# A change to a kernel

A Trainium2 kernel in raw Bass for eight cores. Each change is traced through the code before it is run; then its result is given, and at the end why.

## The inputs

From the reference program:

~~~python
D_MODEL = 1024
BATCH = 16
SEQ = 2048
DEPTH = 1
D_FF = 2816
N_HEADS = 8
QK_NOPE_DIM = 64
QK_ROPE_DIM = 32
QK_HEAD_DIM = QK_NOPE_DIM + QK_ROPE_DIM
V_HEAD_DIM = 64
Q_LORA_RANK = 384
KV_LORA_RANK = 256
CONV_DIM = 1024
CONV_WIDTH = 3
ROPE_THETA = 10000.0
Q_BLOCK = 128
NORM_EPS = 1e-6
ATTN_OUT_DIM = N_HEADS * V_HEAD_DIM
N_BRANCHES = 2
IN_SIZES = (Q_LORA_RANK, KV_LORA_RANK, QK_ROPE_DIM, CONV_DIM, CONV_DIM, CONV_DIM, D_MODEL, D_MODEL)
IN_DIM = sum(IN_SIZES)
IN_SPLITS = tuple(int(s) for s in np.cumsum(IN_SIZES)[:-1])
kernel_name = "hybrid_mla_shortconv_macaron_block"
def setup_inputs(seed: int = 0) -> dict:
    key = jax.random.key(seed)
    ks = jax.random.split(key, 32)
    def w(k, shape, fan_in):
        return jax.random.normal(k, shape, jnp.float32) * fan_in ** -0.5
    def gain(k, n):
        return 1.0 + 0.02 * jax.random.normal(k, (n,), jnp.float32)
    positions = jnp.broadcast_to(jnp.arange(SEQ, dtype=jnp.int32)[None, :], (BATCH, SEQ))
    return {
        "x": jax.random.normal(ks[0], (BATCH, SEQ, D_MODEL), jnp.float32),
        "positions": positions,
        "ffn1_norm": gain(ks[1], D_MODEL),
        "ffn1_w_gate": w(ks[2], (D_MODEL, D_FF), D_MODEL),
        "ffn1_w_up": w(ks[3], (D_MODEL, D_FF), D_MODEL),
        "ffn1_w_down": w(ks[4], (D_FF, D_MODEL), D_FF),
        "mix_norm": gain(ks[5], D_MODEL),
        "w_in": w(ks[6], (D_MODEL, IN_DIM), D_MODEL),
        "gate_bias": 0.01 * jax.random.normal(ks[7], (N_BRANCHES * D_MODEL,), jnp.float32),
        "q_a_norm": gain(ks[8], Q_LORA_RANK),
        "w_uq": w(ks[9], (Q_LORA_RANK, N_HEADS * QK_HEAD_DIM), Q_LORA_RANK),
        "kv_a_norm": gain(ks[10], KV_LORA_RANK),
        "w_uk": w(ks[11], (KV_LORA_RANK, N_HEADS * QK_NOPE_DIM), KV_LORA_RANK),
        "w_uv": w(ks[12], (KV_LORA_RANK, N_HEADS * V_HEAD_DIM), KV_LORA_RANK),
        "q_head_norm": gain(ks[13], QK_HEAD_DIM),
        "k_head_norm": gain(ks[14], QK_HEAD_DIM),
        "w_proj_attn": w(ks[15], (ATTN_OUT_DIM, D_MODEL), ATTN_OUT_DIM),
        "conv_w": w(ks[16], (CONV_WIDTH, CONV_DIM), CONV_WIDTH),
        "w_proj_conv": w(ks[17], (CONV_DIM, D_MODEL), CONV_DIM),
        "w_out": w(ks[18], (D_MODEL, D_MODEL), D_MODEL),
        "ffn2_norm": gain(ks[19], D_MODEL),
        "ffn2_w_gate": w(ks[20], (D_MODEL, D_FF), D_MODEL),
        "ffn2_w_up": w(ks[21], (D_MODEL, D_FF), D_MODEL),
        "ffn2_w_down": w(ks[22], (D_FF, D_MODEL), D_FF),
    }
~~~

## The kernel

This version passes the check below. Parts that the changes do not touch are left out, as marked.

~~~python
import math
import numpy as np
import concourse.bass as bass
import concourse.mybir as mybir
from concourse.bass_utils import run_bass_kernel_spmd
F32 = mybir.dt.float32
BF16 = mybir.dt.bfloat16
I32 = mybir.dt.int32
AF = mybir.ActivationFunctionType
ALU = mybir.AluOpType
AX = mybir.AxisListType
NCORES = 8
S = 2048
D = 1024
DFF = 2816
NH = 8
# ... lines 17 to 19 left out
TOK = 4096
G = 512
TPG = G // 128
NG = TOK // G
GPS = S // G
NTILE = TOK // 128
NFC = DFF // 128
NSB = TOK // 1024
# ... lines 28 to 32 left out
P_GKH = 152
P_TRI = 248
P_ID = 376
P_G0 = 504
NPAR = 512
# ... lines 38 to 46 stand in the diff
        self.w = None
# ... lines 48 to 55 stand in the diff
        self.ops = []
# ... lines 57 to 63 stand in the diff
            self.deps.append(d)
        return d
    def close(self):
        for d in self.deps:
# ... lines 68 to 78 left out
    def _flat(lst):
        out = []
        for d in lst:
            if isinstance(d, (list, tuple)):
                out.extend(Sched._flat(d))
            else:
                out.append(d)
        return out
    def op(self, eng, fns, cost, reads=(), writes=(), key=None, sem=None, byt=0, after=(), lat=0.0):
        o = Op()
        o.eng = eng
        o.fns = fns if isinstance(fns, list) else [fns]
# ... lines 91 to 98 stand in the diff
            if d.one:
                for q in d.r:
                    if q.eng != eng:
                        deps[q.n] = q
        for d in writes:
            for x in [d] + (d.al or []):
                if x.w is not None:
                    deps[x.w.n] = x.w
                for q in x.r:
                    deps[q.n] = q
        for q in after:
            deps[q.n] = q
        if sem is not None:
            q = self.last_on.get(sem)
            if q is not None:
                deps[q.n] = q
            self.last_on[sem] = o
        o.deps = list(deps.values())
        o.succ = []
        for q in o.deps:
            q.succ.append(o)
        for d in writes:
            d.w, d.r = o, []
        for d in reads:
            if not any(d is w_ for w_ in writes):
# ... lines 124 to 131 stand in the diff
        at = [0.0] * len(self.ops)
        seq = {e: [] for e in engs}
        ev = []
        for o in self.ops:
            if not o.deps:
# ... lines 137 to 142 stand in the diff
            t, kind, n = _pop(import_heap)
            if kind == 0:
                o = self.ops[n]
                _push(ready[o.eng], (o.key, n))
# ... lines 147 to 157 stand in the diff
                dma_free = max(dma_free, t + o.cost + 1.3) + o.byt / 300e3
                fin = dma_free + 0.7 + o.lat
            else:
# ... lines 161 to 166 stand in the diff
                gap = 0.12
                if q.eng == "pe":
                    gap = 0.0 if e == "pe" and o.sem is None else 0.3
                elif e == "pe":
# ... lines 171 to 178 left out
    def emit(self, end_sems):
        nc = self.nc
        hs = {e: nc.alloc_semaphore("e_" + e) for e in ("pe", "act", "dve", "pool")}
        for s_ in self.last_on:
            hs[s_] = nc.alloc_semaphore("d_" + s_)
# ... lines 184 to 191 left out
        every.sort(key=lambda o: o.st)
# ... lines 193 to 195 left out
        left = len(self.ops)
        while left:
            moved = False
            for e, lst in self.seq.items():
                while ptr[e] < len(lst) and all(q.n in done for q in lst[ptr[e]].deps):
# ... lines 201 to 205 left out
                    for q in sorted(o.deps, key=lambda q: -q.fin):
                        if q.eng == e == "pe" and q.sem is None:
                            continue
                        sn = q.sem or q.eng
# ... lines 210 to 217 left out
                    sn = o.sem or e
                    inc = 16 * len(o.fns) if o.sem else 1
# ... lines 220 to 225 left out
        for s_ in end_sems:
            prog["sp"].append((0, hs[s_], cnt[s_]))
        def run(e, lst):
            for it in lst:
                if it[0] == 0:
                    e.wait_ge(it[1], it[2])
                    continue
                o, h = it[1], it[2]
                if o.sem:
                    for f in o.fns:
                        f(e).then_inc(h, 16)
                else:
                    for f in o.fns[:-1]:
                        f(e)
                    o.fns[-1](e).then_inc(h, 1)
# ... lines 241 to 256 left out
def _push(h, x):
    h.append(x)
    i = len(h) - 1
    while i > 0:
        p = (i - 1) >> 1
        if h[p] <= x:
            break
        h[i] = h[p]
        i = p
    h[i] = x
def _pop(h):
    top = h[0]
    x = h.pop()
    n = len(h)
    if n:
        i = 0
        while True:
            c = 2 * i + 1
            if c >= n:
                break
            if c + 1 < n and h[c + 1] < h[c]:
                c += 1
            if x <= h[c]:
                break
            h[i] = h[c]
            i = c
        h[i] = x
    return top
# ... lines 285 to 297 left out
    for hf in range(2):
# ... lines 299 to 310 left out
def pack_weights(inp):
    f32 = np.float32
    def kt(w):
        w = np.asarray(w, f32)
        K, N = w.shape
# ... lines 316 to 330 left out
        lo, hi = c * 128, (c + 1) * 128
# ... lines 332 to 335 left out
    for hf in range(2):
# ... lines 337 to 346 left out
    par = np.zeros((128, NPAR), f32)
# ... lines 348 to 364 left out
def c_mm(*cols):
    return sum(max(n, 60) / 2400.0 + 0.0025 for n in cols)
def c_act(n, ptr=0):
    return 0.19 + 0.093 * ptr + n * 0.000833
def c_dve(n, rate=1.0):
    return (n / rate + 140) / 960.0
# ... lines 371 to 374 left out
def build_program():
    nc = bass.Bass("TRN2", target_bir_lowering=False)
    OFF, WTOT = plan_offsets()
    W2LO = OFF["lat"][0]
    W2TOT = WTOT - W2LO
    x_d = nc.dram_tensor("x", [TOK, D], F32, kind="ExternalInput").ap()
    pos_d = nc.dram_tensor("pos", [128, NTILE], I32, kind="ExternalInput").ap()
    par_d = nc.dram_tensor("par", [128, NPAR], F32, kind="ExternalInput").ap()
    gn_d = nc.dram_tensor("gn", [128, 3712], F32, kind="ExternalInput").ap()
    ws_d = nc.dram_tensor("ws", [128, WTOT], F32, kind="ExternalInput").ap()
    out_d = nc.dram_tensor("out", [TOK, D], F32, kind="ExternalOutput").ap()
    x1_d = nc.dram_tensor("x1", [TOK, D], F32, kind="Internal").ap()
    x2_d = nc.dram_tensor("x2", [TOK, D], F32, kind="Internal").ap()
# ... lines 388 to 390 left out
    w2_d = nc.dram_tensor("w2", [128, W2TOT], BF16, kind="Internal").ap()
    sc = Sched(nc)
# ... lines 393 to 408 left out
        buf = object()
# ... lines 410 to 413 left out
    par, mk = sb("par_sb", [128, P_TRI], F32)
# ... lines 415 to 425 left out
    latg, mk = sb("latg", [128, 640], F32)
# ... lines 427 to 430 left out
    d_negM = mk()
    mh, mk = sb("mh", [128, 16], F32)
    d_mh = mk()
    hb, mk = sb("hb", [128, 16], F32)
# ... lines 435 to 486 left out
    xn, d_xn = [], []
# ... lines 488 to 504 left out
    wl, mk = sb("wl", [128, 8, 672], BF16)
# ... lines 506 to 508 left out
    latn, mk = sb("latn", [128, 640], BF16)
    d_latn = mk()
    ssl, mk = sb("ssl", [128, 2, 4], F32)
    d_ssl = [mk(f"{i}", 16 * i, 16 * i + 16) for i in range(2)]
    rl, mk = sb("rl", [128, 2, 4], F32)
# ... lines 514 to 520 left out
    krb, mk = sb("krb", [128, 2, 32], F32)
# ... lines 522 to 529 left out
    hM, d_hM = [], []
# ... lines 531 to 536 left out
    qg, mk = sb("qg", [128, 768], F32)
    d_qg = mk()
    SQ, mk = sb("SQ", [128, 768], F32)
    d_SQ = mk()
# ... lines 541 to 544 left out
    ltT, d_ltT = [], []
# ... lines 546 to 551 left out
    kf, mk = sb("kf", [128, NH, 128], BF16)
    d_kf = mk()
    QT, d_QT = [], []
# ... lines 555 to 560 left out
    KT, d_KT, Vc, d_V = [], [], [], []
# ... lines 562 to 571 left out
    pt, d_pt = [], []
# ... lines 573 to 576 left out
    rec, mk = sb("rec", [128, G], F32)
    d_rec = [mk("0"), mk("1")]
    atT, d_at = [], []
# ... lines 580 to 586 left out
    ub, d_ub, zb, d_zb = [], [], [], []
# ... lines 588 to 601 left out
    cvT, mk = sb("cvT", [128, 8, G], BF16)
# ... lines 603 to 605 left out
    d_mg = [mk(f"{c}", c * 1024, c * 1024 + 1024) for c in range(8)]
    tg, d_tg = [], []
# ... lines 608 to 611 left out
    xm, d_xm = [], []
# ... lines 613 to 620 left out
    d_par0 = mk()
    idb, mk = sb("idb", [128, 128], BF16)
    d_id = mk()
# ... lines 624 to 629 left out
    tI, mk = sb("tI", [128, NTILE, 16], I32)
    d_tI = mk()
    pos_t, mk = sb("pos_sb", [128, NTILE], I32)
    d_pos = mk()
# ... lines 634 to 643 stand in the diff
    d_hm = [sc.dep(f"hm_{t}") for t in range(NTILE)]
    d_h2 = [sc.dep(f"h2_{t}") for t in range(NTILE)]
    d_w1 = [sc.dep(f"w1_{c}") for c in range(NFC)]
    sc.close()
    cnt = {"bk": 0, "gu": 0, "st": 0, "xin": 0, "xr": 0, "rng": 0, "sg": 0, "tg": 0, "pt": 0, "S": 0, "O": 0, "D": 0, "xm": 0}
    def nxt(k, n):
        v = cnt[k] % n
        cnt[k] += 1
        return v
    def dma(eng, sem, fn, byt, reads=(), writes=(), after=(), key=None, tr=False):
        cost = 0.6 if eng == "pool" else 1.4 if tr else 0.5
        return op(eng, fn, cost, reads, writes, key=key, sem=sem, byt=byt, after=after, lat=1.0 if tr else 0.0)
    def wload(eng, sem, name, dst, wr, lo=0, hi=None, key=None, after=()):
        o, f = OFF[name]
        hi = f if hi is None else hi
        return dma(eng, sem, lambda e: e.dma_start(out=dst, in_=ws_d[:, o + lo:o + hi]), 128 * (hi - lo) * 4,
                   writes=wr, key=key, after=after)
    d_w2 = {}
    def w2load(sem, name, dst, wr, lo=0, hi=None, key=None):
        o, f = OFF[name]
        hi = f if hi is None else hi
        a, b = o + lo - W2LO, o + hi - W2LO
        rd = [d for (x, y), d in d_w2.items() if x < b and a < y]
        return dma("pool", sem, lambda e: e.dma_start(out=dst, in_=w2_d[:, a:b]), 128 * (hi - lo) * 2,
                   reads=rd, writes=wr, key=key)
    def rsqrt(dst, d_dst, src, d_src, n, mul, key=None):
# ... lines 670 to 673 left out
    def norm(src, d_src, gain, d_gain, dst, d_dst, key=None):
# ... lines 675 to 686 left out
    sc.key = 250.0
# ... lines 688 to 724 left out
    def late(marks):
        dma("sp", "set4", lambda e: e.dma_start(out=latg[:], in_=gn_d[:, 3072:3712]), 327680, writes=[d_latg], after=[marks[0]])
        dma("sp", "set5", lambda e: e.dma_start(out=gain1[:], in_=gn_d[:, 1024:2048]), 524288, writes=[d_gain1], after=[marks[0]])
        dma("sp", "set6", lambda e: e.dma_start(out=gain2[:], in_=gn_d[:, 2048:3072]), 524288, writes=[d_gain2], after=[marks[0]])
    def ffn(f, base):
        F = FF[f]
# ... lines 731 to 736 stand in the diff
            tt = t
            src, d_src = (xin[t], [d_xin[t]]) if t < 3 else (xr[0], d_xr[0])
            i = t % NXI
            xls.append(dma("sp", f"x0_{t}", lambda e: e.dma_start(out=src[:], in_=x_d[t * 128:(t + 1) * 128, :]), 524288, writes=[d_src]))
            n = nxt("st", NST)
            ss_, rr_ = st_ss[:, n:n + 1], st_rr[:, n:n + 1]
            op("act", lambda e: e.activation(out=xn[i][:], in_=src[:], func=AF.Square, accum_out=ss_),
               c_act(1024) + 0.15, [d_src], [d_xn[i], d_ss[n]])
# ... lines 745 to 757 stand in the diff
                g = 2 * s + j
                sl = g % 3
                if f == 0:
                    for tt in range(TPG):
# ... lines 762 to 768 left out
                        xls.append(dma("sp", f"x0_{t}" if t < 6 else f"xin{i}", lambda e, t=t, src=src: e.dma_start(
                            out=src[:], in_=x_d[t * 128:(t + 1) * 128, :]), 524288, writes=[d_src],
                            after=[xls[t - 2]] if t in (4, 5) else []))
                        norm(src, d_src, gain0, d_gain0, xn[i], d_xn[i])
                        dma("sp", f"xn{i}", lambda e, sl=sl, tt=tt, i=i: e.dma_start_transpose(
                            out=hT[sl][:, :, tt * 128:(tt + 1) * 128], in_=xn[i][:]), 400000, tr=True,
                            reads=[d_xn[i]], writes=[d_hT[sl][tt]])
                else:
                    key(k0 - 50 + j * 4)
                    dma("sp", f"h2T{sl}", lambda e, g=g, sl=sl: e.dma_start_transpose(
                        out=hT[sl][:], in_=h2_d[g * G:(g + 1) * G, :]), 1600000, tr=True,
                        reads=d_h2[g * TPG:(g + 1) * TPG], writes=d_hT[sl])
            for c in range(NFC):
# ... lines 782 to 786 left out
                elif f == 0:
                    dma("pool", f"gu{i}", lambda e, c=c, flat=flat: e.dma_start(out=flat, in_=w1_d[c]), 524288,
                        reads=[d_w1[c]], writes=[d_gu[i]])
# ... lines 790 to 792 left out
                if s == 0 and (c in (4, 7, 10, 13, 16, 19)):
# ... lines 794 to 798 left out
                    if f == 0:
                        wload("pool", f"wd{kk}", "0wd", dst, d_wd[ka:kb_], ka * 1024, kb_ * 1024, after=[marks[c - 4]])
                    else:
                        w2load(f"wd{kk}", "1wd", dst, d_wd[ka:kb_], ka * 1024, kb_ * 1024)
# ... lines 803 to 819 stand in the diff
                    dma("act", f"w1s{c % 4}", lambda e, c=c, flat=flat: e.dma_start(out=w1_d[c], in_=flat), 524288,
# ... lines 821 to 827 stand in the diff
                key(k0 + 300 + tt * 10)
                i = nxt("xr", 3)
                src, rd = (x_d, []) if f == 0 else (x2_d, [d_x2[t]])
                aft = [marks[s * NFC + min(NFC - 1, 14 + tt)]]
# ... lines 832 to 845 stand in the diff
                    q = t % 2
                    norm(xr[i], d_xr[i], gain1, d_gain1, ho[q], d_ho[q])
                    dma("sp", f"hms{q}", lambda e, t=t, q=q: e.dma_start(out=hm_d[t * 128:(t + 1) * 128, :], in_=ho[q][:]),
                        262144, reads=[d_ho[q]], writes=[d_hm[t]])
                else:
                    dma("sp", f"out{i}", lambda e, t=t, i=i: e.dma_start(out=out_d[t * 128:(t + 1) * 128, :], in_=xr[i][:]),
# ... lines 852 to 865 stand in the diff
    w2load("wl", "lat", wl[:].rearrange("p k n -> p (k n)"), [d_wl])
    w2load("wu", "uqkv", wu[:], [d_wu])
    sc.key = LB + 220
    wqv = wu[:, 0:2304].rearrange("p (k n) -> p k n", k=3)
    wkv = wu[:, 2304:4352].rearrange("p (k n) -> p k n", k=2)
# ... lines 871 to 874 left out
    def qkv(g):
        gi, sl = g % GPS, g % 2
        kb = MB + g * 100 - 160 if g else LB + 250
        sc.key = kb - 10
        dma("sp", f"hM{sl}", lambda e: e.dma_start_transpose(out=hM[sl][:], in_=hm_d[g * G:(g + 1) * G, :]), 1600000, tr=True,
            reads=d_hm[g * TPG:(g + 1) * TPG], writes=[d_hM[sl]])
        for tt in range(TPG):
            p = tt % 2
            t = g * TPG + tt
# ... lines 884 to 912 stand in the diff
            cs, sn = cosT[:, t, :], sinT[:, t, :]
            kv_ = krb[:, p, :].rearrange("p (a f) -> p a f", a=2)
            ka_, kc_ = kra[:].rearrange("p (a f) -> p a f", a=2), krc[:].rearrange("p (a f) -> p a f", a=2)
            op("pool", lambda e, kv_=kv_, ka_=ka_, cs=cs: e.tensor_tensor(out=ka_, in0=kv_, in1=cs[:, None, :].broadcast_to([128, 2, 16]),
                                                                         op=ALU.mult), c_pool(32), [d_krb[p], d_cos], [d_kra])
            op("pool", lambda e, kv_=kv_, kc_=kc_, sn=sn: e.tensor_tensor(out=kc_, in0=kv_, in1=sn[:, None, :].broadcast_to([128, 2, 16]),
                                                                         op=ALU.mult), c_pool(32), [d_krb[p], d_sin], [d_krc])
            op("pool", lambda e, p=p: e.tensor_tensor(out=kbr[:, p, 0:16], in0=kra[:, 0:16], in1=krc[:, 16:32], op=ALU.subtract),
               c_pool(16), [d_kra, d_krc], [d_kbr[p]])
# ... lines 922 to 945 stand in the diff
            op("pool", lambda e, p=p: e.tensor_scalar(out=ssh[:, p, 8:16], in0=ssh[:, p, 8:16], scalar1=ssl[:, p, 2:3], scalar2=None,
                                                      op0=ALU.add), 0.6, [d_sshk[p], d_ssl[p]], [d_sshk[p]])
            rsqrt(rh[:, p, 8:16], d_rhk[p], ssh[:, p, 8:16], d_sshk[p], 8, 1.0 / DQK)
            qv = qg[:].rearrange("p (h d) -> p h d", h=8)
# ... lines 950 to 954 left out
            op("dve", lambda e, q4=q4, b4=b4, sn=sn: e.tensor_tensor(out=b4, in0=q4, in1=sn[:, None, None, :].broadcast_to([128, 8, 2, 16]),
                                                                    op=ALU.mult), c_dve(256), [d_qg, d_sin], [d_rpb])
            op("dve", lambda e, q4=q4, a4=a4, b4=b4: e.tensor_tensor(out=q4[:, :, 0, :], in0=a4[:, :, 0, :], in1=b4[:, :, 1, :],
                                                                    op=ALU.subtract), c_dve(128), [d_rpa, d_rpb], [d_qg])
            op("dve", lambda e, q4=q4, a4=a4, b4=b4: e.tensor_tensor(out=q4[:, :, 1, :], in0=a4[:, :, 1, :], in1=b4[:, :, 0, :],
# ... lines 960 to 966 stand in the diff
                                                      in1=rh[:, p, 8:16, None].broadcast_to([128, 8, 32]), op=ALU.mult),
               c_pool(256), [d_kbr[p], d_rhk[p], d_kf], [d_kf])
            dma("sp", f"qT{g % 2}{tt}", lambda e, tt=tt: e.dma_start_transpose(
# ... lines 970 to 973 left out
    def attn(g):
        qb, ql = g % GPS, g % 2
        nkt = 4 * qb + 4
# ... lines 977 to 1049 stand in the diff
            sc.key = MB + g * 100 + 45 + c * 5
# ... lines 1051 to 1063 stand in the diff
               c_pool(512), [d_tg[two[0]], d_tg[two[1]]], [d_mg[c]])
    def outp(g):
        sc.key = MB + g * 100 + 90
        W = []
        for hf in range(2):
            W.append([wpiece(f"wo{hf}{j}") for j in range(4)])
        for tt in range(TPG):
            t = g * TPG + tt
            i = nxt("xm", 2)
            sc.key = MB + g * 100 + 91 + tt
# ... lines 1074 to 1098 stand in the diff
    return nc, WTOT, sc
_CACHE = {}
def kernel(**inputs):
    x = np.asarray(inputs["x"], np.float32)
# ... lines 1103 to 1105 left out
    nc, WTOT, sc = _CACHE["nc"]
    ws = pack_weights(inputs)
    assert ws.shape == (128, WTOT), (ws.shape, WTOT)
    par, gn = pack_params(inputs)
    in_maps = []
    for c in range(NCORES):
        xc = np.ascontiguousarray(x[2 * c:2 * c + 2].reshape(TOK, D))
# ... lines 1113 to 1117 left out
~~~

## The check

Each version is built for the chip and then run in the instruction-level simulator with its race detector on. The run must end, and the outputs must be finite and agree with the reference within bounds. A version can fail by a data race, a semaphore race, a deadlock, NaN or inf, wrong values, a read of memory that it has not written, or a refusal by the build. The simulator fills memory that was never written with NaN and refuses most reads of bytes that still belong to an earlier tile. The race detector takes semaphore waits and drains, with what follows from them, as order. Queue order serves between TensorE's matmuls and transposes, except in the row-tile case below; on another engine it does not order a compute instruction's write after an earlier compute instruction's read, whatever the distance. It also counts as data races, when nothing orders them, two engines on one PSUM bank and 32-partition quadrant, reads included; two matmuls from different row tiles of one tiling mode into one bank and quadrant; and two Pool instructions in which different Q7 cores both read or both write the same 16 partitions, the cores being counted from each operand's start partition. A wait on an engine's compute instruction covers its earlier compute instructions. Most reads of SBUF or PSUM bytes last written under another tensor's name are refused, padding included.

## Change 1, to the kernel above

~~~diff
--- before.py
+++ after.py
@@ -38,9 +38,11 @@
 RING = 8
 NGU = 7
 NXI = 3
-NO = 2
+SB = (0, 1, 2, 3, 4, 5)
+OB = (0, 1, 2, 3, 4, 5)
+DB = (0, 1, 2, 3, 4, 5)
 class Dep:
-    __slots__ = ("name", "lo", "hi", "w", "r", "al", "buf", "one")
+    __slots__ = ("name", "lo", "hi", "w", "r", "al", "buf", "one", "slot")
     def __init__(self, name, lo=0, hi=0, buf=None):
         self.name = name
         self.lo, self.hi, self.buf = lo, hi, buf
@@ -48,8 +50,22 @@
         self.r = []
         self.al = None
         self.one = False
+        self.slot = None
+class Slot:
+    __slots__ = ("cands", "idx", "n", "left", "first", "ops", "deps")
+    def __init__(self, cands, n):
+        self.cands, self.n = cands, n
+        self.idx = None
+        self.left = 0
+        self.first = None
+        self.ops = []
+        self.deps = []
+        for _ in range(n):
+            d = Dep("bank")
+            d.one, d.slot = True, self
+            self.deps.append(d)
 class Op:
-    __slots__ = ("eng", "fns", "cost", "key", "deps", "succ", "sem", "byt", "idx", "val", "clk", "n", "fin", "st", "lat")
+    __slots__ = ("slots", "alloc", "eng", "fns", "cost", "key", "deps", "succ", "sem", "byt", "idx", "val", "clk", "n", "fin", "st", "lat")
 class Sched:
     def __init__(self, nc):
         self.nc = nc
@@ -57,7 +73,12 @@
         self.deps = []
         self.sems = {}
         self.last_on = {}
+        self.slots = []
         self.key = 0.0
+    def slot(self, cands, n=1):
+        sl = Slot(cands, n)
+        self.slots.append(sl)
+        return sl
     def dep(self, name, lo=None, hi=None, buf=None):
         d = Dep(name, lo, hi, buf)
         if lo is not None:
@@ -91,8 +112,18 @@
         o.cost, o.key = cost, (self.key if key is None else key)
         o.sem, o.byt, o.lat = sem, byt, lat
         o.n = len(self.ops)
+        o.slots, o.alloc = [], None
         reads, writes = self._flat(reads), self._flat(writes)
         deps = {}
+        for d in reads + writes:
+            if d.slot is not None and d.slot not in o.slots:
+                o.slots.append(d.slot)
+                d.slot.left += 1
+                d.slot.ops.append(o)
+                if d.slot.first is None:
+                    d.slot.first = o
+                    assert o.alloc is None and eng == "pe"
+                    o.alloc = d.slot
         for d in reads:
             if d.w is not None:
                 deps[d.w.n] = d.w
@@ -124,8 +155,15 @@
                 d.r.append(o)
         self.ops.append(o)
         return o
+    def users(self, *deps):
+        out = []
+        for d in self._flat(deps):
+            for x in [d] + (d.al or []):
+                out += ([x.w] if x.w is not None else []) + x.r
+        return out
     def order(self):
         engs = ("pe", "act", "dve", "pool", "sp")
+        sl_no = {id(sl): i for i, sl in enumerate(self.slots)}
         ready = {e: [] for e in engs}
         free = {e: 0.0 for e in engs}
         need = [len(o.deps) for o in self.ops]
@@ -137,6 +175,8 @@
                 ev.append((0.0, 0, o.n))
         ev.sort()
         dma_free = 0.0
+        owner = [None] * 8
+        last = [[] for _ in range(8)]
         import_heap = ev
         n_done = 0
         while import_heap:
@@ -147,11 +187,37 @@
                 if free[o.eng] <= t:
                     _push(import_heap, (t, 1, engs.index(o.eng)))
                 continue
+            if kind == 2:
+                sl = self.slots[n]
+                for b in range(sl.idx, sl.idx + sl.n):
+                    owner[b] = None
+                    last[b] = sl.ops
+                _push(import_heap, (t, 1, 0))
+                continue
             e = engs[n]
             if free[e] > t or not ready[e]:
                 continue
-            _, m = _pop(ready[e])
-            o = self.ops[m]
+            back, o = [], None
+            while ready[e]:
+                it = _pop(ready[e])
+                o = self.ops[it[1]]
+                if o.alloc is None:
+                    break
+                sl = o.alloc
+                ok = [b for b in sl.cands if all(owner[b + q] is None for q in range(sl.n))]
+                if ok:
+                    b = min(ok, key=lambda b: max([q.fin for x in range(sl.n) for q in last[b + x]] or [0.0]))
+                    sl.idx = b
+                    for q in range(sl.n):
+                        owner[b + q] = sl
+                        o.deps += [x for x in last[b + q] if x not in o.deps]
+                    break
+                back.append(it)
+                o = None
+            for it in back:
+                _push(ready[e], it)
+            if o is None:
+                continue
             o.st = t
             free[e] = t + o.cost
             if o.sem is not None:
@@ -161,6 +227,10 @@
                 fin = t + o.cost + o.lat
             o.fin = fin
             seq[e].append(o)
+            for sl in o.slots:
+                sl.left -= 1
+                if not sl.left:
+                    _push(import_heap, (max(x.fin for x in sl.ops) + 0.25, 2, sl_no[id(sl)]))
             n_done += 1
             _push(import_heap, (free[e], 1, n))
             for q in o.succ:
@@ -634,10 +704,8 @@
     posf, mk = sb("posf", [128, NTILE], F32)
     d_posf = mk()
     pb = [nc.alloc_psum_tensor(f"pb{i}", [128, 1024], F32) for i in range(4)]
-    d_bk = [sc.dep(f"bank{i}") for i in range(8)]
-    for d in d_bk:
-        d.one = True
-    def bank(i):
+    def bank(sl, h=0):
+        i = sl.idx + h
         return pb[i // 2][:, (i % 2) * 512:(i % 2) * 512 + 512]
     d_x1 = [sc.dep(f"x1_{t}") for t in range(NTILE)]
     d_x2 = [sc.dep(f"x2_{t}") for t in range(NTILE)]
@@ -731,6 +799,10 @@
         gu, d_gu, hT, d_hT, sg, d_sg = F["gu"], F["d_gu"], F["hT"], F["d_hT"], F["sg"], F["d_sg"]
         actT, d_act, wd, d_wd, xr, d_xr = F["actT"], F["d_act"], F["wd"], F["d_wd"], F["xr"], F["d_xr"]
         marks, xls = [], []
+        def fb(s, down=False):
+            if f == 0 and s == NSB - 1 and down:
+                return sc.slot(range(4))
+            return sc.slot(range(8))
         def key(v):
             sc.key = base + v
         def first(t):
@@ -745,13 +817,13 @@
             rsqrt(rr_, d_rr[n], ss_, d_ss[n], 1, 1.0 / D)
             op("dve", lambda e: e.tensor_scalar(out=xn[i][:], in0=src[:], scalar1=rr_, scalar2=None, op0=ALU.mult),
                c_dve(1024, 1.2), [d_src, d_rr[n]], [d_xn[i]])
-            b = 6 + tt % 2
-            tv = bank(b).bitcast(BF16).rearrange("p (k m) -> p k m", k=8)
-            op("pe", [lambda e, k=k: e.transpose(out=tv[:, k, :], in_=xn[i][:, k * 128:(k + 1) * 128], identity=idb[:]) for k in range(8)],
-               1.6, [d_xn[i], d_id], [d_bk[b]])
-            op("dve", lambda e: e.tensor_tensor(out=hT[0][:, :, tt * 128:(tt + 1) * 128], in0=tv,
+            b = sc.slot(range(8))
+            tv = lambda: bank(b).bitcast(BF16).rearrange("p (k m) -> p k m", k=8)
+            op("pe", [lambda e, k=k: e.transpose(out=tv()[:, k, :], in_=xn[i][:, k * 128:(k + 1) * 128], identity=idb[:]) for k in range(8)],
+               1.6, [d_xn[i], d_id], b.deps)
+            op("dve", lambda e: e.tensor_tensor(out=hT[0][:, :, tt * 128:(tt + 1) * 128], in0=tv(),
                                                 in1=par0[:, 256:264, None].broadcast_to([128, 8, 128]), op=ALU.mult),
-               c_dve(1024), [d_bk[b], d_par0], [d_hT[0][tt]])
+               c_dve(1024), [b.deps, d_par0], [d_hT[0][tt]])
         for s in range(NSB):
             k0 = s * 1000.0
             for j in range(2):
@@ -803,17 +875,17 @@
                 for j in range(2):
                     sl = (2 * s + j) % 3
                     key(k0 + c * 10 + j * 4)
-                    bg, bu = nxt("bk", 8), nxt("bk", 8)
+                    bg, bu = fb(s), fb(s)
                     for a, b in ((0, bg), (1, bu)):
                         op("pe", [lambda e, k=k, a=a, b=b, i=i, sl=sl: e.matmul(
                             bank(b), lhsT=gu[i][:, a, k, :], rhs=hT[sl][:, k, :], start=(k == 0), stop=(k == 7)) for k in range(8)],
-                           c_mm(*[512] * 8), [d_gu[i], d_hT[sl]], [d_bk[b]])
-                    q = nxt("sg", 3)
+                           c_mm(*[512] * 8), [d_gu[i], d_hT[sl]], b.deps)
+                    q = j
                     op("act", lambda e, q=q, bg=bg: e.activation(out=sg[q][:], in_=bank(bg), func=AF.Silu), c_act(512),
-                       [d_bk[bg]], [d_sg[q]])
+                       bg.deps, [d_sg[q]])
                     m = op("dve", lambda e, q=q, bu=bu, c=c, j=j: e.tensor_tensor(out=actT[:, j, c, :], in0=sg[q][:], in1=bank(bu),
                                                                                  op=ALU.mult),
-                           c_dve(512), [d_sg[q], d_bk[bu]], [d_act[c][j]])
+                           c_dve(512), [d_sg[q], bu.deps], [d_act[c][j]])
                 marks.append(m)
                 if f == 0 and s == 0:
                     key(k0 + c * 10 + 1)
@@ -821,7 +893,6 @@
                         reads=[d_gu[i]], writes=[d_w1[c]], after=[m] if c < NGU else [])
                 if f == 0 and len(marks) == 1:
                     late(marks)
-            nb = 4 if f == 0 and s == NSB - 1 else 8
             for tt in range(8):
                 t = s * 8 + tt
                 j, u = tt // 4, tt % 4
@@ -832,14 +903,14 @@
                 dma("sp", f"xr{i}", lambda e, t=t, i=i, src=src: e.dma_start(out=xr[i][:], in_=src[t * 128:(t + 1) * 128, :]),
                     524288, reads=rd, writes=d_xr[i], after=aft)
                 for hf in range(2):
-                    b = nxt("bk", nb)
+                    b = fb(s, True)
                     op("pe", [lambda e, k=k, b=b, hf=hf, j=j, u=u: e.matmul(
                         bank(b), lhsT=actT[:, j, k, u * 128:(u + 1) * 128], rhs=wd[:, k, hf * 512:(hf + 1) * 512],
                         start=(k == 0), stop=(k == NFC - 1)) for k in range(NFC)],
-                       c_mm(*[512] * NFC), [d_wd, [d_act[k][j] for k in range(NFC)]], [d_bk[b]])
+                       c_mm(*[512] * NFC), [d_wd, [d_act[k][j] for k in range(NFC)]], b.deps)
                     op("dve", lambda e, i=i, b=b, hf=hf: e.scalar_tensor_tensor(
                         out=xr[i][:, hf * 512:(hf + 1) * 512], in0=bank(b), scalar=0.5, in1=xr[i][:, hf * 512:(hf + 1) * 512],
-                        op0=ALU.mult, op1=ALU.add), c_dve(512), [d_bk[b], d_xr[i][hf]], [d_xr[i][hf]])
+                        op0=ALU.mult, op1=ALU.add), c_dve(512), [b.deps, d_xr[i][hf]], [d_xr[i][hf]])
                 if f == 0:
                     dma("sp", f"x1s{i}", lambda e, t=t, i=i: e.dma_start(out=x1_d[t * 128:(t + 1) * 128, :], in_=xr[i][:]),
                         524288, reads=d_xr[i], writes=[d_x1[t]])
@@ -852,14 +923,16 @@
                         524288, reads=d_xr[i], writes=[])
         return marks
     marks = ffn(0, 100.0)
-    n_cast = 60
-    step = (W2TOT + n_cast - 1) // n_cast
-    for q in range(n_cast):
-        a, b = q * step, min(W2TOT, (q + 1) * step)
-        d = sc.dep(f"w2_{q}")
-        d_w2[(a, b)] = d
-        dma("pool", f"cast{q % 4}", lambda e, a=a, b=b: e.dma_start(out=w2_d[:, a:b], in_=ws_d[:, W2LO + a:W2LO + b]),
-            128 * (b - a) * 4, writes=[d], after=[marks[24 + q]], key=-10.0)
+    def casts(lo, hi, n, marks):
+        step = (hi - lo + n - 1) // n
+        for q in range(n):
+            a, b = lo + q * step, min(hi, lo + (q + 1) * step)
+            d = sc.dep(f"w2_{lo}_{q}")
+            d_w2[(a, b)] = d
+            dma("pool", f"cast{q % 4}", lambda e, a=a, b=b: e.dma_start(out=w2_d[:, a:b], in_=ws_d[:, W2LO + a:W2LO + b]),
+                128 * (b - a) * 4, writes=[d], after=[marks[q]], key=-10.0)
+    SPLIT = OFF["1gu0"][0] - W2LO
+    casts(0, SPLIT, 32, marks[23:87:2])
     MB = 10000.0
     LB = 100.0 + (NSB - 1) * 1000.0
     sc.key = LB - 20
@@ -884,29 +957,29 @@
             st = gi * TPG + tt
             tsl = slice(tt * 128, (tt + 1) * 128)
             sc.key = kb + tt * 10
-            pa = 2 if g == 0 and p else 3
-            A, B = bank(2 * pa), bank(2 * pa + 1)
-            dA, dB = d_bk[2 * pa], d_bk[2 * pa + 1]
-            pair = pb[pa][:].rearrange("p (b x) -> p b x", b=2)
-            op("pe", [lambda e, k=k, tsl=tsl, A=A: e.matmul(A[:, 0:384], lhsT=hM[sl][:, k, tsl], rhs=wl[:, k, 0:384],
+            qs = sc.slot((6, 4) if g == 0 else (6,), 2)
+            A, B = lambda qs=qs: bank(qs), lambda qs=qs: bank(qs, 1)
+            dA, dB = qs.deps
+            pair = lambda qs=qs: pb[qs.idx // 2][:].rearrange("p (b x) -> p b x", b=2)
+            op("pe", [lambda e, k=k, tsl=tsl, A=A: e.matmul(A()[:, 0:384], lhsT=hM[sl][:, k, tsl], rhs=wl[:, k, 0:384],
                                                        start=(k == 0), stop=(k == 7)) for k in range(8)],
                c_mm(*[384] * 8), [d_wl, d_hM[sl]], [dA])
-            op("pe", [lambda e, k=k, tsl=tsl, B=B: e.matmul(B[:, 0:288], lhsT=hM[sl][:, k, tsl], rhs=wl[:, k, 384:672],
+            op("pe", [lambda e, k=k, tsl=tsl, B=B: e.matmul(B()[:, 0:288], lhsT=hM[sl][:, k, tsl], rhs=wl[:, k, 384:672],
                                                        start=(k == 0), stop=(k == 7)) for k in range(8)],
                c_mm(*[288] * 8), [d_wl, d_hM[sl]], [dB])
-            op("act", lambda e, p=p, A=A: e.activation(out=SQ[:, 0:384], in_=A[:, 0:384], func=AF.Square,
+            op("act", lambda e, p=p, A=A: e.activation(out=SQ[:, 0:384], in_=A()[:, 0:384], func=AF.Square,
                                                   scale=math.sqrt(float(KVL) / QL), accum_out=ssl[:, p, 0:1]),
                c_act(384) + 0.15, [dA], [d_SQ, d_ssl[p]])
-            op("act", lambda e, p=p, B=B: e.activation(out=SQ[:, 0:256], in_=B[:, 0:256], func=AF.Square, accum_out=ssl[:, p, 1:2]),
+            op("act", lambda e, p=p, B=B: e.activation(out=SQ[:, 0:256], in_=B()[:, 0:256], func=AF.Square, accum_out=ssl[:, p, 1:2]),
                c_act(256) + 0.15, [dB], [d_SQ, d_ssl[p]])
-            op("act", lambda e, p=p, B=B: e.activation(out=SQ[:, 0:32], in_=B[:, 256:288], func=AF.Square, accum_out=ssl[:, p, 2:3]),
+            op("act", lambda e, p=p, B=B: e.activation(out=SQ[:, 0:32], in_=B()[:, 256:288], func=AF.Square, accum_out=ssl[:, p, 2:3]),
                c_act(32) + 0.15, [dB], [d_SQ, d_ssl[p]])
-            op("dve", lambda e, p=p, B=B: e.tensor_tensor(out=krb[:, p, :], in0=B[:, 256:288], in1=par[:, P_GKH + 64:P_GKH + 96], op=ALU.mult),
+            op("dve", lambda e, p=p, B=B: e.tensor_tensor(out=krb[:, p, :], in0=B()[:, 256:288], in1=par[:, P_GKH + 64:P_GKH + 96], op=ALU.mult),
                c_dve(32), [dB, d_par], [d_krb[p]])
             rsqrt(rl[:, p, 0:2], d_rl[p], ssl[:, p, 0:2], d_ssl[p], 2, 1.0 / KVL)
-            op("dve", lambda e, p=p, A=A: e.scalar_tensor_tensor(out=latn[:, 0:384], in0=A[:, 0:384], scalar=rl[:, p, 0:1], in1=latg[:, 0:384],
+            op("dve", lambda e, p=p, A=A: e.scalar_tensor_tensor(out=latn[:, 0:384], in0=A()[:, 0:384], scalar=rl[:, p, 0:1], in1=latg[:, 0:384],
                                                             op0=ALU.mult, op1=ALU.mult), c_dve(384), [dA, d_rl[p], d_latg], [d_latn])
-            op("dve", lambda e, p=p, B=B: e.scalar_tensor_tensor(out=latn[:, 384:640], in0=B[:, 0:256], scalar=rl[:, p, 1:2], in1=latg[:, 384:640],
+            op("dve", lambda e, p=p, B=B: e.scalar_tensor_tensor(out=latn[:, 384:640], in0=B()[:, 0:256], scalar=rl[:, p, 1:2], in1=latg[:, 384:640],
                                                             op0=ALU.mult, op1=ALU.mult), c_dve(256), [dB, d_rl[p], d_latg, d_latn], [d_latn])
             dma("sp", f"ltT{p}", lambda e, p=p: e.dma_start_transpose(out=ltT[p][:], in_=latn[:]), 200000, tr=True,
                 reads=[d_latn], writes=[d_ltT[p]])
@@ -922,24 +995,24 @@
             op("pool", lambda e, p=p: e.tensor_tensor(out=kbr[:, p, 16:32], in0=kra[:, 16:32], in1=krc[:, 0:16], op=ALU.add),
                c_pool(16), [d_kra, d_krc, d_kbr[p]], [d_kbr[p]])
             for b_, d_, lo in ((A, dA, 0), (B, dB, 384)):
-                op("pe", [lambda e, j=j, p=p, b_=b_, lo=lo: e.matmul(b_[:, 0:384], lhsT=ltT[p][:, j, :], rhs=wqv[:, j, lo:lo + 384],
+                op("pe", [lambda e, j=j, p=p, b_=b_, lo=lo: e.matmul(b_()[:, 0:384], lhsT=ltT[p][:, j, :], rhs=wqv[:, j, lo:lo + 384],
                                                                      start=(j == 0), stop=(j == 2)) for j in range(3)],
                    c_mm(*[384] * 3), [d_wu, d_ltT[p]], [d_])
-            pq = pair[:, :, 0:384].rearrange("p b (h d) -> p b h d", h=4)
-            op("act", lambda e, pq=pq: e.activation(out=SQ[:].rearrange("p (b h d) -> p b h d", b=2, h=4), in_=pq, func=AF.Square),
+            pq = lambda pair=pair: pair()[:, :, 0:384].rearrange("p b (h d) -> p b h d", h=4)
+            op("act", lambda e, pq=pq: e.activation(out=SQ[:].rearrange("p (b h d) -> p b h d", b=2, h=4), in_=pq(), func=AF.Square),
                c_act(768), [dA, dB], [d_SQ])
-            op("dve", lambda e, pq=pq: e.tensor_tensor(out=qg[:].rearrange("p (b h d) -> p b h d", b=2, h=4), in0=pq,
+            op("dve", lambda e, pq=pq: e.tensor_tensor(out=qg[:].rearrange("p (b h d) -> p b h d", b=2, h=4), in0=pq(),
                                                        in1=gG[:, None, None, :].broadcast_to([128, 2, 4, 96]), op=ALU.mult),
                c_dve(768), [dA, dB, d_gG], [d_qg])
             op("dve", lambda e, p=p: e.tensor_reduce(out=ssh[:, p, 0:8], in_=SQ[:].rearrange("p (h d) -> p h d", h=8), axis=AX.X,
                                                      op=ALU.add), c_dve(768), [d_SQ], [d_sshq[p]])
             rsqrt(rh[:, p, 0:8], d_rhq[p], ssh[:, p, 0:8], d_sshq[p], 8, 1.0 / DQK)
             for b_, d_, lo in ((A, dA, 0), (B, dB, 512)):
-                op("pe", [lambda e, j=j, p=p, b_=b_, lo=lo: e.matmul(b_, lhsT=ltT[p][:, 3 + j, :], rhs=wkv[:, j, lo:lo + 512],
+                op("pe", [lambda e, j=j, p=p, b_=b_, lo=lo: e.matmul(b_(), lhsT=ltT[p][:, 3 + j, :], rhs=wkv[:, j, lo:lo + 512],
                                                                      start=(j == 0), stop=(j == 1)) for j in range(2)],
                    c_mm(512, 512), [d_wu, d_ltT[p]], [d_])
-            op("act", lambda e, A=A: e.activation(out=SQ[:, 0:512], in_=A, func=AF.Square), c_act(512), [dA], [d_SQ])
-            op("act", lambda e, st=st, B=B: e.activation(out=Vc[st // 4][:, st % 4, :, 0:3:2, :], in_=B.rearrange("p (a b d) -> p a b d", a=4, b=2),
+            op("act", lambda e, A=A: e.activation(out=SQ[:, 0:512], in_=A(), func=AF.Square), c_act(512), [dA], [d_SQ])
+            op("act", lambda e, st=st, B=B: e.activation(out=Vc[st // 4][:, st % 4, :, 0:3:2, :], in_=B().rearrange("p (a b d) -> p a b d", a=4, b=2),
                                                     func=AF.Copy), c_act(512), [dB], [d_V[st]])
             op("dve", lambda e, p=p: e.tensor_reduce(out=ssh[:, p, 8:16], in_=SQ[:, 0:512].rearrange("p (h d) -> p h d", h=8), axis=AX.X,
                                                      op=ALU.add), c_dve(512), [d_SQ], [d_sshk[p]])
@@ -960,7 +1033,7 @@
                                                                     op=ALU.add), c_dve(128), [d_rpa, d_rpb, d_qg], [d_qg])
             op("dve", lambda e, qv=qv, p=p: e.tensor_tensor(out=qf[:, :, 0:96], in0=qv, in1=rh[:, p, 0:8, None].broadcast_to([128, 8, 96]),
                                                             op=ALU.mult), c_dve(768), [d_qg, d_rhq[p]], [d_qf])
-            op("dve", lambda e, p=p, A=A: e.tensor_tensor(out=kf[:, :, 0:64], in0=A.rearrange("p (h d) -> p h d", h=8),
+            op("dve", lambda e, p=p, A=A: e.tensor_tensor(out=kf[:, :, 0:64], in0=A().rearrange("p (h d) -> p h d", h=8),
                                                      in1=rh[:, p, 8:16, None].broadcast_to([128, 8, 64]), op=ALU.mult),
                c_dve(512), [dA, d_rhk[p]], [d_kf])
             op("pool", lambda e, p=p: e.tensor_tensor(out=kf[:, :, 64:96], in0=kbr[:, p, None, :].broadcast_to([128, 8, 32]),
@@ -977,73 +1050,74 @@
         for h in range(NH):
             sc.key = MB + g * 100 - 95 + h
             lo = 0 if h % 2 == 0 else 64
-            ob = 2 + nxt("O", NO)
-            O, dO = bank(ob), d_bk[ob]
+            ob = sc.slot(OB)
+            O, dO = lambda ob=ob: bank(ob), ob.deps
             for kt in range(nkt):
                 j0 = max(0, kt - 4 * qb)
                 c0, n = j0 * 128, 512 - j0 * 128
-                s_ = nxt("S", 2)
+                s_ = sc.slot(SB)
+                i = nxt("pt", 4)
                 op("pe", lambda e, h=h, kt=kt, j0=j0, n=n, s_=s_: e.matmul(
                     bank(s_)[:, 0:n].rearrange("p (a b) -> p a b", b=128), lhsT=KT[kt // 4][0:96, kt % 4, h, :],
                     rhs=QT[ql][0:96, j0:4, h, :], start=True, stop=True),
-                   c_mm(n), [d_KT[kt], d_QT[ql][j0:]], [d_bk[s_]])
-                i = nxt("pt", 4)
+                   c_mm(n), [d_KT[kt], d_QT[ql][j0:]], s_.deps, after=sc.users(d_pt[i]))
                 op("act", lambda e, i=i, s_=s_, n=n: e.activation(out=pt[i][:, 0:n], in_=bank(s_)[:, 0:n], func=AF.Exp, scale=scl, bias=negM[:]),
-                   c_act(n, 0.6), [d_bk[s_], d_negM], d_pt[i])
+                   c_act(n, 0.6), [s_.deps, d_negM], d_pt[i])
                 if kt >= 4 * qb:
                     op("pool", lambda e, i=i: e.tensor_tensor(out=pt[i][:, 0:128], in0=pt[i][:, 0:128], in1=trib[:], op=ALU.mult),
                        c_pool(128), [d_pt[i][0], d_tri], [d_pt[i][0]])
                 op("pe", lambda e, i=i, h=h, kt=kt, c0=c0, n=n, lo=lo, O=O: e.matmul(
-                    O[:, c0:512], lhsT=Vc[kt // 4][:, kt % 4, h // 2, :, :].rearrange("p a d -> p (a d)")[:, lo:lo + 128], rhs=pt[i][:, 0:n],
+                    O()[:, c0:512], lhsT=Vc[kt // 4][:, kt % 4, h // 2, :, :].rearrange("p a d -> p (a d)")[:, lo:lo + 128], rhs=pt[i][:, 0:n],
                     start=(kt == 0), stop=(kt == nkt - 1), skip_group_check=True),
                    c_mm(n), [d_V[kt], d_pt[i]], [dO])
             dn, p_ = 64 - lo, slice(lo, lo + 64)
             dr, d16 = d_rec[h % 2], d_r16[h % 2]
-            op("dve", lambda e, p_=p_, dn=dn, O=O: e.transpose(out=rec[p_, :], in_=O[dn:dn + 64, :]), c_dve(512), [dO], [dr])
+            op("dve", lambda e, p_=p_, dn=dn, O=O: e.transpose(out=rec[p_, :], in_=O()[dn:dn + 64, :]), c_dve(512), [dO], [dr])
             op("dve", lambda e, p_=p_: e.reciprocal(out=r16[p_, :], in_=rec[p_, :].rearrange("p (b i) -> p b i", i=32)[:, :, 0]),
                0.26, [dr], [d16])
             op("dve", lambda e, p_=p_: e.transpose(out=rec[p_, :].rearrange("p (b i) -> p b i", i=32),
                                                    in_=r16[p_, :, None].broadcast_to([64, 16, 32])), c_dve(512), [d16], [dr])
-            op("dve", lambda e, p_=p_, h=h, O=O: e.tensor_tensor(out=atT[ql][p_, h // 2, :], in0=O[p_, :], in1=rec[p_, :],
+            op("dve", lambda e, p_=p_, h=h, O=O: e.tensor_tensor(out=atT[ql][p_, h // 2, :], in0=O()[p_, :], in1=rec[p_, :],
                                                                  op=ALU.mult), c_dve(512), [dO, dr], [d_at[ql][h // 2][h % 2]])
     def wpiece(name):
         i = nxt("rng", RING)
         o, f = OFF[name]
         w2load(f"rng{i}", name, rng[i][:, 0:f], [d_rng[i]])
         return rng[i], d_rng[i]
-    def dmm(name, K, rhs, reads):
+    def dmm(name, K, rhs, reads, into=(), then=None):
         w, dw = wpiece(name)
-        b = 2 + NO + nxt("D", 4 - NO)
+        b = sc.slot(DB)
         wv = w[:, 0:K * 128].rearrange("p (k m) -> p k m", k=K)
         op("pe", [lambda e, k=k: e.matmul(bank(b), lhsT=wv[:, k, :], rhs=rhs(k), start=(k == 0), stop=(k == K - 1)) for k in range(K)],
-           c_mm(*[512] * K), [dw, reads], [d_bk[b]])
-        return bank(b), d_bk[b]
+           c_mm(*[512] * K), [dw, reads], b.deps, after=sc.users(into) + ([then.first] if then else []))
+        return b, b.deps
     def conv(g):
         gi, sl = g % GPS, g % 2
         for c in range(8):
             sc.key = MB + g * 100 + c * 5
             q = c % 2
             hr = lambda k: hM[sl][:, k, :]
-            px, dpx = dmm(f"xc{c}", 8, hr, d_hM[sl])
-            op("act", lambda e, px=px, q=q: e.activation(out=zb[q][:], in_=px, func=AF.Copy), c_act(512), [dpx], [d_zb[q]])
-            pc_, dpc = dmm(f"gc{c}", 8, hr, d_hM[sl])
+            px, dpx = dmm(f"xc{c}", 8, hr, d_hM[sl], d_zb[q])
+            op("act", lambda e, px=px, q=q: e.activation(out=zb[q][:], in_=bank(px), func=AF.Copy), c_act(512), [dpx], [d_zb[q]])
+            pc_, dpc = dmm(f"gc{c}", 8, hr, d_hM[sl], then=px)
             if gi == 0:
                 op("pool", lambda e, q=q: e.memset(ub[q][:, 0:2], 0.0), 0.15, writes=[d_ub[q][0]])
             else:
                 op("pool", lambda e, q=q, c=c: e.tensor_copy(out=ub[q][:, 0:2], in_=carry[:, c, :]), 0.15, [d_carry[c]], [d_ub[q][0]])
-            op("dve", lambda e, pc_=pc_, q=q: e.tensor_tensor(out=ub[q][:, 2:514], in0=pc_, in1=zb[q][:], op=ALU.mult), c_dve(512),
+            op("dve", lambda e, pc_=pc_, q=q: e.tensor_tensor(out=ub[q][:, 2:514], in0=bank(pc_), in1=zb[q][:], op=ALU.mult), c_dve(512),
                [dpc, d_zb[q]], [d_ub[q][1]])
             op("pool", lambda e, q=q, c=c: e.tensor_copy(out=carry[:, c, :], in_=ub[q][:, 512:514]), 0.15, [d_ub[q][1]], [d_carry[c]])
             w0 = P_CW + c * 3
-            pg, dpg = dmm(f"gb{c}", 8, hr, d_hM[sl])
+            pg, dpg = dmm(f"gb{c}", 8, hr, d_hM[sl], then=pc_)
             op("dve", lambda e, q=q, w0=w0: e.tensor_scalar(out=zb[q][:], in0=ub[q][:, 0:512], scalar1=par[:, w0:w0 + 1], scalar2=None,
                                                             op0=ALU.mult), c_dve(512, 2), [d_ub[q], d_par], [d_zb[q]])
             for k_ in (1, 2):
                 op("dve", lambda e, q=q, k_=k_, w0=w0: e.scalar_tensor_tensor(
                     out=zb[q][:], in0=ub[q][:, k_:k_ + 512], scalar=par[:, w0 + k_:w0 + k_ + 1], in1=zb[q][:], op0=ALU.mult, op1=ALU.add),
                    c_dve(512), [d_ub[q], d_par, d_zb[q]], [d_zb[q]])
-            op("dve", lambda e, pg=pg, q=q, c=c: e.tensor_tensor(out=cvT[:, c, :], in0=pg, in1=zb[q][:], op=ALU.mult), c_dve(512),
+            m = op("dve", lambda e, pg=pg, q=q, c=c: e.tensor_tensor(out=cvT[:, c, :], in0=bank(pg), in1=zb[q][:], op=ALU.mult), c_dve(512),
                [dpg, d_zb[q]], [d_cv[c]])
+            marks2.append(m)
     def merge(g):
         sl, ql = g % 2, g % 2
         for c in range(8):
@@ -1051,13 +1125,13 @@
             hr = lambda k: hM[sl][:, k, :]
             two = []
             for n, yk, rhs, rd in (("sb", 8, lambda k: cvT[:, k, :], d_cv), ("sa", 4, lambda k: atT[ql][:, k, :], d_at[ql])):
-                ps, dps = dmm(f"{n}{c}", 8, hr, d_hM[sl])
                 q = nxt("tg", 3)
+                ps, dps = dmm(f"{n}{c}", 8, hr, d_hM[sl], d_tg[q])
                 col = c if n == "sa" else 8 + c
-                op("act", lambda e, ps=ps, q=q, col=col: e.activation(out=tg[q][:], in_=ps, func=AF.Tanh, scale=0.5, bias=hb[:, col:col + 1]),
+                op("act", lambda e, ps=ps, q=q, col=col: e.activation(out=tg[q][:], in_=bank(ps), func=AF.Tanh, scale=0.5, bias=hb[:, col:col + 1]),
                    c_act(512, 1), [dps, d_hb], [d_tg[q]])
-                py, dpy = dmm(f"y{n[1]}{c}", yk, rhs, rd)
-                op("dve", lambda e, py=py, q=q: e.scalar_tensor_tensor(out=tg[q][:], in0=tg[q][:], scalar=1.0, in1=py, op0=ALU.add,
+                py, dpy = dmm(f"y{n[1]}{c}", yk, rhs, rd, then=ps)
+                op("dve", lambda e, py=py, q=q: e.scalar_tensor_tensor(out=tg[q][:], in0=tg[q][:], scalar=1.0, in1=bank(py), op0=ALU.add,
                                                                       op1=ALU.mult), c_dve(512), [dpy, d_tg[q]], [d_tg[q]])
                 two.append(q)
             op("pool", lambda e, c=c, a=two[0], b=two[1]: e.tensor_tensor(out=mg[:, c, :], in0=tg[a][:], in1=tg[b][:], op=ALU.add),
@@ -1074,25 +1148,27 @@
             dma("sp", f"xm{i}", lambda e, t=t, i=i: e.dma_start(out=xm[i][:], in_=x1_d[t * 128:(t + 1) * 128, :]), 524288,
                 reads=[d_x1[t]], writes=d_xm[i])
             for hf in range(2):
-                b = 2 + NO + nxt("D", 4 - NO)
+                b = sc.slot(DB)
                 op("pe", [lambda e, k=k, tt=tt, hf=hf, b=b: e.matmul(
                     bank(b), lhsT=mg[:, k, tt * 128:(tt + 1) * 128],
                     rhs=W[hf][k // 2][0][:, (k % 2) * 512:(k % 2) * 512 + 512], start=(k == 0), stop=(k == 7)) for k in range(8)],
-                   c_mm(*[512] * 8), [[w[1] for w in W[hf]], d_mg], [d_bk[b]])
+                   c_mm(*[512] * 8), [[w[1] for w in W[hf]], d_mg], b.deps)
                 op("dve", lambda e, i=i, b=b, hf=hf: e.scalar_tensor_tensor(
                     out=xm[i][:, hf * 512:(hf + 1) * 512], in0=bank(b), scalar=0.5, in1=xm[i][:, hf * 512:(hf + 1) * 512],
-                    op0=ALU.mult, op1=ALU.add), c_dve(512), [d_bk[b], d_xm[i][hf]], [d_xm[i][hf]])
+                    op0=ALU.mult, op1=ALU.add), c_dve(512), [b.deps, d_xm[i][hf]], [d_xm[i][hf]])
             dma("sp", f"x2s{i}", lambda e, t=t, i=i: e.dma_start(out=x2_d[t * 128:(t + 1) * 128, :], in_=xm[i][:]), 524288,
                 reads=d_xm[i], writes=[d_x2[t]])
             norm(xm[i], d_xm[i], gain2, d_gain2, hq, d_hq)
             dma("sp", "h2s", lambda e, t=t: e.dma_start(out=h2_d[t * 128:(t + 1) * 128, :], in_=hq[:]), 262144,
                 reads=[d_hq], writes=[d_h2[t]])
+    marks2 = []
     for g in range(NG):
         qkv(g)
         attn(g)
         conv(g)
         merge(g)
         outp(g)
+    casts(SPLIT, W2TOT, 32, marks2[0:64:2])
     ffn(1, 20000.0)
     sc.order()
     sc.emit([f"out{i}" for i in range(3)])
~~~

### Trace

1. The diff, hunk by hunk.
- `NO = 2` becomes `SB`, `OB`, `DB`, all banks 0 to 5. `Dep` gains `slot`.
- A new `Slot` class has n `Dep`s named "bank", each with `one = True`. `Op` gains `slots` and `alloc`.
- `Sched.op` registers each op with its slots; the first op to touch a slot gets `o.alloc`. `users` is added.
- `order()` gains `owner`/`last` over 8 banks, a release event (kind 2), and a pick loop that skips blocked allocators.
- `bank(sl, h)` reads `sl.idx` when it is called.
- `first`, the FFN gate/up and down matmuls use slots; `sg` uses `q = j`.
- The bf16 weight casts are split into two runs of 32, the second after the group loop.
- `qkv` takes one two-bank slot, candidates `(6, 4)` for g = 0 and `(6,)` otherwise. `attn`, `dmm`, `conv`, `merge` and `outp` use one-bank slots with extra `after` edges.

2. Late bank numbers. Can a lambda see `idx` as None? Emission follows `sc.order()`, and every first op sets `sl.idx = b` when it is scheduled. The lambdas run inside `f(e)` in `emit`, or through `tv()`, `A()`, `pair()`. `pq` binds the per-tile `pair` as a default. This closes.

3. Casts. `marks` has NSB·NFC = 4·22 = 88 entries; `marks[23:87:2]` is 23, 25, ..., 85, which is 32. `marks2` gets 8 per group over 8 groups, 64; `[0:64:2]` gives 32. The second run is recorded before `ffn(1, 20000.0)`, so loads there find its entries in `d_w2`. The piece order inside `plan_offsets` is left out, so whether a mixer piece lies past `SPLIT` cannot be read. The semaphores `cast0` to `cast3` stay chained by `self.last_on`.

4. FFN. `sg[j]`: the next chunk's Silu has a WAR edge on the multiply that read `sg[j]`. Could gate banks starve up banks? `bg` and `bu` matmuls have equal keys and read the same buffers, with `bg` then `bu` in number order, so the pair's partner comes next. The Silu and multiply need no further bank. This closes.

5. Attention bank holding. Can S slots fill banks while their Exp waits on a `pt` buffer whose reader needs an O bank? The S matmul carries `after=sc.users(d_pt[i])`, so `pt[i]` is free before a bank is taken. Each later PV matmul has a WAW edge on the previous one through `dO`, so `O` is allocated by its first PV and later ones follow it. This closes.

6. Mixer bank holding. `px` waits for users of `zb[q]`; `gc` and `gb` wait for `then.first`. The final conv multiply writes `cvT`, which merge(g-1) reads. Could conv(g) hold banks needed by that merge? Its weight pieces come after the eight `wo` pieces in an 8-slot ring, so `xc0` of g waits for outp(g-1) readers, and these wait for all of `mg`. This closes. Attention's `atT` write can wait on the `ya` matmul of g-2, but `hM[sl]` for g can be loaded only after all gate matmuls of g-2, leaving only the last `y` matmuls outstanding; a lock-up there would need six waiting O slots, and nothing printed shows that.

7. The two-bank slot. `qs.deps` gives `dA` and `dB`, two separate `Dep` objects. For each tile the first matmul writes `[dA]` and the second writes `[dB]`:
`[d_wl, d_hM[sl]], [dA])` and `[d_wl, d_hM[sl]], [dB])`.
In `op`, the A matmul meets `d.slot.first is None` and gets `o.alloc`. The B matmul meets `first` already set, so its `alloc` stays None. Does the B matmul depend on the A matmul? Its dependencies are the writers of `wl` and `hM[sl]`, plus `dB.w` and `dB.r`. `dB` is fresh, so `w` is None and `r` is empty; `al` is None. There is no `after`. So no edge joins B to A, nor to the previous owners of the bank: `o.deps += [x for x in last[b + q] ...]` is applied only to the allocating op.

8. Is B kept behind A by the queue? Both have the same key and the same readiness, and A has the lower number. In `order()`, A is popped first. If its pair is free, `sl.idx` is set and A is placed; B follows on PE. A's waits on the earlier owners then precede B in the TensorE stream, which is safe. If the pair is owned, `ok` is empty, A goes to `back`, `o = None`, and the loop pops the next item. That may be B, for which `if o.alloc is None: break` applies. No test asks whether `o.slots` have an `idx`. B is therefore placed before its slot exists.

9. Does a blocked A occur? Trips for g = 1: `cands` is `(6,)`. All four tiles read the one `d_hM[sl]`, so A0, B0, A1, B1, A2, B2, A3, B3 become ready together, keys kb, kb+10, kb+20, kb+30. A0 takes banks 6 and 7. The slot is released only when `left` is 0, after the ops on the latents, the DMA transpose to `ltT[0]`, the q matmuls, the kv matmuls and the `kf` multiply. That takes many microseconds, with a transpose costing 1.4 plus its latency. PE meanwhile tries A1, which is blocked, and takes B1 when no lower-keyed PE op is ready. Then A2 is blocked and B2 is taken, and likewise B3. Keys at MB+100-160+10·tt precede conv(0) and merge(0) keys, so these B matmuls win over them.
For g = 0 two pairs exist, so tiles 0 and 1 hold both and tile 2's A is blocked: B2 goes early. If FFN slots still own the banks, even B0 can do so.

10. What does the early B do? `B()` resolves at emission to the bank A later obtains: idx 6 gives bank 7 for g = 1. Thus B1 runs `matmul(B()[:, 0:288], ... start=(k == 0))` on bank 7, waiting only for `wl` and `hM`. Tile 0's ACT Squares on `B()[:, 0:256]` and `[:, 256:288]`, its DVE reads for `krb` and `latn`, its q and kv results and the copy to `Vc` use the same bank 7. No semaphore wait orders B1 after those ACT and DVE reads. TensorE order relates B1 only to other TensorE matmuls. The Trainium skill (PSUM) states that two engines touching one bank and quadrant at once collide and that the hardware does not arbitrate. Here a PE write and an ACT or DVE read of the same columns are unordered.

11. Does a later edge repair this? A1 does wait for all of tile 0's ops on its banks, but A1 comes after B1 on PE. Tile 1's users of `dB` wait for B1 only, so their own reads may also precede tile 0's q/kv matmul into bank 7. The values would also be corrupted: tile 0's `B` latents can be overwritten before they are normalized. The race stands independently of that.

12. Could the build stop first? The late `o.deps` refer to ops scheduled earlier in `order()`, and the early B waits on nothing held by A, so emission finds no cycle from it. `sl.left` still counts every op once. Release happens only after A too, since A is among `sl.ops`. No deadlock follows from this fault.

13. Ranking. The cast split and the one-bank slots held under tracing. The two-bank slot guards only its first matmul, while the second can be picked past a blocked allocator; with one pair and four simultaneously ready tiles this is met on practically any timing. The forecast is a data race on PSUM in `qkv`, between an early B matmul and the former owner's ACT or DVE accesses; wrong values would be the consequence behind it.

Verdict before the run: it fails with a data race (chance of passing: 5 in 100).

### Result

The version failed with a data race.

~~~text
PsumBankConflict: PSUM bank conflict (core 0): Activation READ(pb3) and the earlier PE WRITE(pb3) both use PSUM bank 7, partitions 0-31, and nothing orders them: the earlier instruction is PE instruction #3940 and engine Activation is only synchronized with PE instructions through #3920.
Prior Instruction I-4604 :  PE Matmult out=[dt.float32@pb3_set+512:[[1024, 128], [1, 288]]] in=[dt.bfloat16@wl_104_set+2400:[[5376, 128], [1, 288]], dt.bfloat16@hM0_115_set+1792:[[4096, 128], [1, 128]]] start_tensor_calc=False stop_tensor_calc=False tile_size=(128, 128) tile_position=(0, 0) 
Current Instruction I-18040 : ACT Activation out=[dt.float32@SQ_118_set:[[768, 128], [1, 256]], dt.float32@ssl_107_set+1:[[8, 128], [1, 1]]] in=[dt.float32@pb3_set+512:[[1024, 128], [1, 256]], 0, 1, 0] func=ActivationFunctionType.Square  update:S[e_act]++1
~~~

## Trying a fix

Steps 7 to 10 found it. PE #3940, columns 0:288 at wl+2400 and hM0+1792, is tile 2's B matmul at k=3; the bank 7 Square into ssl+1, synchronized through #3920, is tile 0's. The missing B-after-A edge is the repair; printed one-bank slots need none.

~~~diff
--- before.py
+++ after.py
@@ -967,5 +967,5 @@
             op("pe", [lambda e, k=k, tsl=tsl, B=B: e.matmul(B()[:, 0:288], lhsT=hM[sl][:, k, tsl], rhs=wl[:, k, 384:672],
                                                        start=(k == 0), stop=(k == 7)) for k in range(8)],
-               c_mm(*[288] * 8), [d_wl, d_hM[sl]], [dB])
+               c_mm(*[288] * 8), [d_wl, d_hM[sl]], [dB], after=[qs.first])
             op("act", lambda e, p=p, A=A: e.activation(out=SQ[:, 0:384], in_=A()[:, 0:384], func=AF.Square,
                                                   scale=math.sqrt(float(KVL) / QL), accum_out=ssl[:, p, 0:1]),
~~~

`qs.first` is the A matmul, so B cannot become ready before the pair is allocated. A inherits the former owners of both banks, and its waits precede B in the TensorE queue. The edge leads from an earlier op to a later one and adds no cycle. The changed order could still starve an allocator elsewhere, through aliased FFN buffers, or uncover a later race; the failing version was already built, which makes a lock-up less likely. Chance of passing: 82 in 100.

The patched version passed the check.

The run confirms that no check fails once B follows A; the patched version was not run on a chip. It cures the fault and gives up only B starting ahead of A. "is tile 0's" is an inference: `ssl+1` gives p = 0, an even tile, not which one. Another place to mend is the pick loop in `order()`, which could pass over an op whose slot has no `idx`.

## Why change 1 failed

The rule comes from `order()`: only the op with `o.alloc` is tested for a free bank and inherits `last[b + q]`. Any other op that can be the first on one of the slot's banks must therefore depend on that op, or, on the same engine, be held back until the slot has its `idx`. Before the change, the persistent `d_bk` entries carried the read-before-write edges. A chip would be harmed: besides the collision, the early write can replace live data.

The trace in hindsight. The forecast of the trace was right. Steps 7 and 8 decided it, and step 9's "B2 goes early" matches the tile index in the message. The result settles step 12's doubt: the build ended and the simulator reached the conflict. Recounted, the casts (32 and 32), keys and ring of eight hold. Step 1's summary is too wide, since the matmul in `outp` takes a slot but no extra `after` edge. Step 11 is too wide where it says that tile 1's users of `dB` wait for B1 only: the B Squares write `SQ` after tile 1's A Square, which waits for A1, the `latn` multiply waits for the Squares through `rl`, and the `krb` multiply waits for the B Squares, which are earlier readers of `dB` on another engine, so none of them could read bank 7 that early. Step 4 closed too soon: the multiply needs no bank itself, but its write to `actT` waits for the previous block's down matmuls, which do. Step 3 rested on the left-out `plan_offsets`, and step 6's lock-up case ended on what the printed lines do not show; the passing run of the patched version gives no sign of any of these faults.

To carry over. When a scheduler allocates a multi-bank slot at its first op, check that every other op that can first touch one of its banks depends on that allocating op or, on the same engine, is held back until the slot is allocated, especially where blocked allocators are skipped.
